# A change to a kernel

A Trainium2 kernel in Tile. Each change is traced through the code before it is run; then its result is given, and at the end why.

## The inputs

From the reference program:

~~~python
D_MODEL = 1024
BATCH = 1
SEQ = 1024
DEPTH = 1
D_MIX = 2 * D_MODEL
D_SSM = D_MIX // 2
SSM_HEAD_DIM = 64
SSM_HEADS = D_SSM // SSM_HEAD_DIM
SSM_GROUPS = 2
SSM_HEADS_PER_GROUP = SSM_HEADS // SSM_GROUPS
D_STATE = 128
D_CONV = 5
CHUNK = 128
D_XBC = D_SSM + 2 * SSM_GROUPS * D_STATE
D_ATTN = D_MIX - D_SSM
ATTN_HEADS = 8
ATTN_HEAD_DIM = D_ATTN // ATTN_HEADS // 2
ATTN_V_DIM = 2 * ATTN_HEAD_DIM
Q_BLOCK = 128
D_IN_PROJ = D_SSM + D_XBC + 2 * SSM_HEADS + 4 * D_ATTN
ALPHA = (2.0 * DEPTH) ** 0.25
BETA = (8.0 * DEPTH) ** -0.25
LN_EPS = 1e-5
RMS_EPS = 1e-5
kernel_name = "hybrid_ssd_diffattn_deepnorm_encoder"
_first_inputs = setup_inputs
_narrow_inputs = setup_inputs
_drawn_inputs = setup_inputs
~~~

## The kernel

This version passes the check below. Parts that the changes do not touch are left out, as marked.

~~~python
import math
from contextlib import ExitStack
import concourse.bass as bass
import concourse.tile as tile
from concourse import mybir
from concourse.masks import make_identity
from concourse._compat import with_exitstack
F32 = mybir.dt.float32
F32R = mybir.dt.float32r
F16 = mybir.dt.float16
U32 = mybir.dt.uint32
AF = mybir.ActivationFunctionType
ALU = mybir.AluOpType
PSUM = bass.MemoryType.PSUM
DRAM = bass.MemoryType.DRAM
S = 1024
D = 1024
KB = 8
NCH = 8
NB = 52
Z0, X0, DT0 = 0, 1024, 2560
Q0, K0, V0, G0 = 2592, 3616, 4640, 5664
EPS = 1e-5
ALPHA = 2.0 ** 0.25
MARGIN = 0.8
def col_bcast(ap, n):
    return ap.unsqueeze(len(ap.shape)).broadcast_to(list(ap.shape) + [n])
def _tiles(args):
    return [a.tensor.name for a in args if hasattr(a, "tensor")]
def _width(ap):
    n = 1
    for s in ap.shape[1:]:
        n *= s
    return n
class Loom:
    def __init__(self, tc):
        self.tc = tc
        self.free = {}
        self.ready = {}
        self.used = {}
        self.by = {}
        self.busy = {}
        self.held = set()
        self.lanes = []
        self.count = 0
# ... lines 46 to 62 left out
    def slot(self, key, start, cost):
        busy = self.busy.setdefault(key, [])
        i = len(busy)
        while i and busy[i - 1][1] > start:
            i -= 1
        while i < len(busy) and busy[i][0] - start < cost:
            start = max(start, busy[i][1])
            i += 1
        busy.insert(i, (start, start + cost))
        del busy[:-300]
        return start
    def add(self, gen, rank, margin=MARGIN):
        self.lanes.append([0.0, rank, self.count, gen, None, margin])
        self.count += 1
    def run(self, until=None):
        while self.lanes and not (until and until()):
            now = self.free.get("PE", 0.0)
            best = None
            for ln in self.lanes:
                if ln[4] is not None and not ln[4]():
                    continue
                k = (max(ln[0], now), ln[1], ln[2])
                if best is None or k < best[0]:
                    best = (k, ln)
            ln = best[1]
            ln[4] = None
            try:
                w = next(ln[3])
            except StopIteration:
                self.lanes.remove(ln)
                continue
            if w is None:
                ln[0] = 0.0
            elif callable(w):
                ln[0], ln[4] = 0.0, w
            else:
                ln[0] = ln[5] + max(self.ready.get(t, 0.0) for t in _tiles(w if isinstance(w, tuple) else (w,)))
class Engine:
    def __init__(self, loom, engine, key, cost, pinned=False):
        self.loom, self.engine, self.key, self.cost, self.pinned = loom, engine, key, cost, pinned
    def __getattr__(self, op):
        f = getattr(self.engine, op)
        def call(*args, **kw):
            r = f(*args, **kw)
            if self.pinned:
                self.loom.tc.keep_in_program_order(r)
            args = list(args)
            out = kw.pop("out") if "out" in kw else args.pop(0)
            outs = [out] + ([kw.pop("accum_out")] if "accum_out" in kw else [])
            ins = [a for a in args + list(kw.values()) if hasattr(a, "shape")]
            func = next((a for a in args if isinstance(a, AF)), kw.get("op"))
            self.loom.note(self.key, self.cost(op, out, ins, func), _tiles(outs), _tiles(ins))
            return r
        return call
class Pool:
    def __init__(self, loom, pool, under=(), fifo=True):
        self.loom, self.pool, self.rings, self.fifo = loom, pool, {}, fifo
        self.base = max([0.0] + [max(loom.ready.get(t, 0.0), loom.used.get(t, 0.0))
                                 for p in under for ring in p.rings.values() for t in ring])
    def tile(self, shape, dtype, name, tag=None, bufs=1):
        t = self.pool.tile(list(shape), dtype, name=name, tag=tag or name, bufs=bufs)
        ring = self.rings.setdefault(tag or name, [])
        if len(ring) == bufs:
            last = {o: max(self.loom.ready.get(o, 0.0), self.loom.used.get(o, 0.0)) for o in ring}
            old = ring[0] if self.fifo else min(ring, key=lambda o: (o in self.loom.held, last[o]))
            ring.remove(old)
            self.loom.ready[t.name] = last[old]
        else:
            self.loom.ready[t.name] = self.base
        ring.append(t.name)
        return t
def _pe_cost(op, out, ins, func=None):
    n = _width(out)
    if op == "transpose":
        return 0.107
    if ins[0].dtype == F32R:
        return max(0.107, n * 0.000417 + 0.003)
    return max(0.214, n * 0.00167)
def _dve_cost(op, out, ins, func=None):
    n = _width(out)
    if op == "reciprocal":
        return 0.06 + n * 0.0083
    if op in ("bn_stats", "tensor_reduce"):
        return 0.06 + _width(ins[0]) * 0.00105
    fast = op in ("tensor_scalar", "tensor_copy") and ins[0].space != PSUM
    return 0.07 + n * (0.00055 if fast else 0.00105)
_table = {AF.Silu: "silu", AF.Exp: "exp", AF.Ln: "exp"}
def _act_cost(op, out, ins, func=None, state=[None]):
    cost = 0.12 + _width(out) * 0.00083
    table = _table.get(func, state[0])
    if table != state[0]:
        state[0] = table
        cost += 1.3
    return cost
def _pool_cost(op, out, ins, func=None):
    if op == "tensor_scalar":
        return 0.07 + _width(out) * 0.001
    return 0.07 + _width(out) * (0.00225 if func is not ALU.pow else 0.4)
def _dma_cost(op, out, ins, func=None):
    return 0.05 + out.shape[0] * _width(out) * 4 / 300e3
# ... lines 163 to 170 left out
):
    nc = tc.nc
    loom = Loom(tc)
    T = Engine(loom, nc.tensor, "PE", _pe_cost, pinned=True)
    V = Engine(loom, nc.vector, "DVE", _dve_cost)
    A = Engine(loom, nc.scalar, "ACT", _act_cost)
    P = Engine(loom, nc.gpsimd, "POOL", _pool_cost)
    VO = Engine(loom, nc.vector, "DVE", _dve_cost, pinned=True)
    AO = Engine(loom, nc.scalar, "ACT", _act_cost, pinned=True)
    SP = Engine(loom, nc.sync, "DMA", _dma_cost)
    x, out = x[0], out[0]
    w_in, w_out, conv_w = w_in[0], w_out[0], conv_w[0]
    def open_pool(stack, name, under=(), **kw):
        return Pool(loom, stack.enter_context(tc.tile_pool(name=name, bufs=1, **kw)), under, kw.get("space") != PSUM)
    const = open_pool(ctx, "const")
# ... lines 186 to 190 left out
    def bank(shape=(128, 512)):
        return pm.tile(shape, F32, name="bk", bufs=4)
    def dma(dst, src):
        SP.dma_start(dst, src)
    def transpose(dst, src, n=128):
        T.transpose(dst, src, ident[:n, :n])
    ident = const.tile([128, 128], F32, name="ident")
    make_identity(nc, ident)
    ones = const.tile([128, 128], F32, name="ones")
    P.memset(ones, 1.0)
    ones_r = const.tile([128, 128], F32R, name="ones_r")
    V.tensor_copy(ones_r, ones)
    mhalf = const.tile([128, 1], F32, name="mhalf")
    P.memset(mhalf, -0.5)
    dist = const.tile([128, 1920], F16, name="dist")
    cols = const.tile([128, 104], F32, name="cols")
    bro = const.tile([128, 80], F32, name="bro")
    neg_lam = const.tile([128, 1], F32, name="neg_lam")
    c_eg, c_eb, c_cw, c_cb, c_sg, c_sub = 0, 8, 16, 76, 88, 96
    a_log, dt_bias, d_skip = bro[:, 0:32], bro[:, 32:64], bro[:, 64:80]
    mv = [const.tile([128, 2], F32, name=f"mv{b}") for b in range(NCH)]
    rstd = [const.tile([128, 1], F32, name=f"rstd{b}") for b in range(NCH)]
    h_hi = [[hp.tile([128, 512], F32R, name=f"hh{h}_{k}") for k in range(KB)] for h in range(2)]
    h_lo = [[hp.tile([128, 512], F32R, name=f"hl{h}_{k}") for k in range(KB)] for h in range(2)]
    h_done = [0, 0]
    h_used = [0, 0]
    def stage_w(col, i, pool, bufs):
        st = pool.tile([128, 4, 128], F32, name="wst", bufs=bufs)
        return st, w_in[512 * i:512 * i + 512, col:col + 128].rearrange("(k p) n -> p k n", p=128)
    def places_w():
        return [wp.tile([128, 4, 128], F32R, name=n, bufs=4) for n in ("whi", "wlo")]
    def split_w(st, hi, lo, act=A):
        act.copy(hi, st)
        P.tensor_sub(lo, st, hi.bitcast(F32))
        return hi, lo
    class Block:
        def __init__(self, col, evac, when=None, after=None):
            self.col, self.evac, self.when, self.after = col, evac, when, after
            self.w, self.begun = [], 0
            self.pair = self.last = False
# ... lines 231 to 286 left out
    y_dram = [dr.tile([128, 16, 128], F32, name=f"yd{k}") for k in range(8)]
    acs_dr = [dr.tile([16, NCH, 128], F32, name=f"acs_d{d}") for d in range(2)]
    zd = [dr.tile([NCH, 128, 512], F32, name=f"zd{g}") for g in range(2)]
# ... lines 290 to 292 left out
    s_p = open_pool(sx, "s_p", space=PSUM)
    sp = open_pool(sx, "sp")
    late = {}
    def sbank(shape=(128, 512)):
        return s_p.tile(shape, F32, name="sb", bufs=4)
    sel = sp.tile([64, 32], F32, name="sel")
    V.tensor_add(sel, ident[0:64, 0:32], ident[0:64, 32:64])
    dts, acs, nacs, ef, dec, wend = [
        sp.tile([128, 2, NCH, 16], F32, name=n) for n in ("dts", "acs", "nacs", "ef", "dec", "wend")]
    an = sp.tile([128, 32], F32, name="an")
    class Group:
        def __init__(self):
            self.x_done = 0
            self.bc = {}
            self.z_done = 0
            self.fwd = 0
            self.diag = [0, 0]
            self.gate = self.started = 0
            self.prepared = False
            self.q = []
    G = [Group(), Group()]
    conv_turn = [0, 0]
    def conv_block(b, when, dst_of, after):
        hold = {}
        def evac(half, ps):
            if half == 0:
                raw = hold["raw"] = g0p.tile([128, S + 4], F32, name="raw", bufs=2)
                P.memset(raw[:, 0:2], 0.0)
                P.memset(raw[:, S + 2:S + 4], 0.0)
            A.copy(hold["raw"][:, 2 + 512 * half:514 + 512 * half], ps)
        def tap(k):
            return cols[:, c_cw + 12 * k + b:c_cw + 12 * k + b + 1]
# ... lines 325 to 340 left out
        queue.append(Block(X0 + 128 * b, evac, when, lambda: loom.add(conv(), 3)))
    def to_tokens(src, put):
        for half in range(2):
            pt = bank((128, 4, 128))
            yield (src, pt)
            for j in range(4):
                c = 4 * half + j
                transpose(pt[:, j, :], src[:, 128 * c:128 * c + 128])
            put(half, pt)
    def bc_block(g, name, when=None):
        def after(dst):
            G[g].bc[name] = dst
            return
            yield
        conv_block((8 if name == "b" else 10) + g, when,
                   lambda: sp.tile([128, S], F32, name=name + "_ch"), after)
    def x_block(g, j, when=None):
        gr = G[g]
        def dst():
            if j == 0:
                gr.xt = [(late["yl"] if g else g0p).tile([128, 4, 512], F32, name=f"xt{h}")
                         for h in range(2)]
            return g0p.tile([128, S], F32, name="xc")
        def after(xc):
            yield from to_tokens(
                xc, lambda half, pt: A.copy(gr.xt[half][:, :, 128 * j:128 * j + 128], pt))
            gr.x_done += 1
        conv_block(4 * g + j, when, dst, after)
    def z_block(g, j, when=None):
        def evac(half, ps):
            zr = late["sq"].tile([128, 512], F32, name="zr", bufs=2)
            A.copy(zr, ps)
            def tail():
                pt = bank((128, 4, 128))
                yield (zr, pt)
                for i in range(4):
                    transpose(pt[:, i, :], zr[:, 128 * i:128 * i + 128])
                zs = late["sq"].tile([128, 4, 128], F32, name="zs", tag="zr", bufs=2)
                A.activation(zs, pt, AF.Silu)
                dma(zd[g][4 * half:4 * half + 4, :, 128 * j:128 * j + 128].rearrange("c p n -> p c n"), zs)
                G[g].z_done += 1
            loom.add(tail(), 2)
        queue.append(Block(Z0 + 512 * g + 128 * j, evac, when))
    with tc.tile_pool(name="dp", bufs=1) as dp_, tc.tile_pool(name="p0", bufs=1) as p0_:
        dp, p0 = Pool(loom, dp_), Pool(loom, p0_)
        rows = p0.tile([128, 128], F32, name="rows")
        P.memset(rows, 0.0)
        P.iota(dist, pattern=[[-1, 1920]], base=896, channel_multiplier=1,
               allow_small_or_imprecise_dtypes=True)
        up = dp.tile([128, 128], F32, name="up")
        low = dp.tile([128, 128], F32, name="low")
        up_i = sp.tile([128, 128], U32, name="up_i")
        wd = dp.tile([128, KB, 32], F32, name="wd")
        wd2 = dp.tile([128, KB, 64], F32R, name="wd2")
        dtc = dp.tile([64, S], F32, name="dtc")
        sm = [dp.tile([128, 2, NCH, 16], F32, name=f"sm{i}") for i in range(4)]
        xn = {}
        def load_x(b):
            xn[b] = p0.tile([128, D], F32, name="xb", bufs=8)
            dma(xn[b], x[128 * b:128 * b + 128, :])
        nmr = [p0.tile([128, 1], F32, name=f"nmr{b}") for b in range(NCH)]
        def row_stats(b):
            st = p0.tile([128, 2, 6], F32, name="st", bufs=4)
            for j in range(2):
                VO.bn_stats(st[:, j, :], xn[b][:, 512 * j:512 * j + 512])
            VO.bn_aggr(mv[b], st)
            ve = p0.tile([128, 1], F32, name="ve", bufs=4)
            P.tensor_scalar(ve, mv[b][:, 1:2], EPS, 1.0, op0=ALU.add, op1=ALU.mult)
            P.tensor_tensor(rstd[b], ve, mhalf, op=ALU.pow)
            P.tensor_scalar(nmr[b], mv[b][:, 0:1], rstd[b], -1.0, op0=ALU.mult, op1=ALU.mult)
        def row_norm(b, eng, t=slice(0, D)):
            if eng is VO:
                VO.tensor_scalar(xn[b][:, t], xn[b][:, t], mv[b][:, 0:1], rstd[b],
                                 op0=ALU.subtract, op1=ALU.mult)
            else:
                AO.activation(xn[b][:, t], xn[b][:, t], AF.Identity, scale=rstd[b], bias=nmr[b])
        def load_rows():
            for r, src in ((c_eg, ln_emb_g), (c_eb, ln_emb_b)):
                dma(rows[r:r + 8, :], src.rearrange("(k p) -> k p", p=128))
            for r, src in ((c_cb, conv_b[0]), (c_sg, ssm_norm_g[0]), (c_sub, subln_g[0])):
                n = src.shape[0] // 128
                dma(rows[r:r + n, :], src.rearrange("(k p) -> k p", p=128))
            dma(rows[c_cw:c_cw + 60, :], conv_w.rearrange("t (k p) -> (t k) p", p=128))
        def to_channels():
            for half in range(2):
                for kk in range(0, KB, 4):
                    pts = [sbank() for _ in range(4)]
                    for js in ((0, 1, 2), (3,)):
                        for k in range(kk, kk + 4):
# ... lines 430 to 436 left out
                            t = p0.tile([128, 512], F32, name="ht", bufs=4)
# ... lines 438 to 457 left out
        def lambdas():
            lq = dp.tile([128, 4, 64], F32, name="lq")
            for i, src in enumerate((lambda_q1, lambda_k1, lambda_q2, lambda_k2)):
                dma(lq[:, i, :], src[0].partition_broadcast(128))
            lp = dp.tile([128, 2, 64], F32, name="lp")
            ls = dp.tile([128, 2], F32, name="ls2")
            V.tensor_mul(lp[:, 0, :], lq[:, 0, :], lq[:, 1, :])
            V.tensor_mul(lp[:, 1, :], lq[:, 2, :], lq[:, 3, :])
            V.tensor_reduce(ls, lp, axis=mybir.AxisListType.X, op=ALU.add)
            A.activation(ls, ls, AF.Exp)
            V.tensor_sub(ls[:, 0:1], ls[:, 0:1], ls[:, 1:2])
            V.tensor_scalar(neg_lam, ls[:, 0:1], 0.8 - 0.6, -1.0, op0=ALU.add, op1=ALU.mult)
        def steps_lane():
            for half in range(2):
                ps = bank()
                for k in range(KB):
# ... lines 474 to 476 left out
                    T.matmul(ps[0:64], wd2[:, k, :], h_hi[half][k], start=(k == 0), stop=False)
                    T.matmul(ps[0:64], wd2[:, k, :], h_lo[half][k], start=False, stop=(k == KB - 1))
                A.copy(dtc[:, 512 * half:512 * half + 512], ps[0:64])
            P.affine_select(out=up, in_=ones, pattern=[[1, 128]], compare_op=ALU.is_ge,
                            fill=0.0, base=0, channel_multiplier=-1)
            P.affine_select(out=low, in_=ones, pattern=[[-1, 128]], compare_op=ALU.is_ge,
                            fill=0.0, base=0, channel_multiplier=1)
            VO.tensor_copy(up_i, up)
            for i, src in enumerate((A_log_fwd, A_log_bwd, dt_bias_fwd, dt_bias_bwd, D_skip)):
                dma(bro[:, 16 * i:16 * i + 16], src[0].partition_broadcast(128))
            lambdas()
            pt = bank()
            yield (dtc, pt)
            for c in range(NCH):
                T.matmul(pt[:, 32 * c:32 * c + 32], dtc[:, 128 * c:128 * c + 128], sel,
                         start=True, stop=True)
            u, e, z, p = sm
            for d in range(2):
# ... lines 495 to 535 left out
            row = dp.tile([128, 2, 128], F32, name="acs_row")
            V.tensor_copy(row, pt[:, 0:256].rearrange("p (d l) -> p d l", d=2))
            for d in range(2):
                for c in range(NCH):
                    dma(acs_dr[d][:, c, :], row[16 * c:16 * c + 16, d, :])
            late["steps"] = True
        for name in ("b", "c"):
            bc_block(0, name)
        load_x(0)
        load_x(1)
        load_rows()
        load_x(2)
        load_x(3)
        dma(wd, w_in[:, DT0:DT0 + 32].rearrange("(k p) n -> p k n", p=128))
        queue[0].pair = True
        first = []
        for i in range(2):
            for b in queue[:2]:
                st, src = stage_w(b.col, i, p0, 4)
                dma(st, src)
                first.append((b, st))
        for b in range(4, 8):
            load_x(b)
        row_stats(0)
        row_stats(1)
        row_norm(0, AO)
        ptc = bank()
        transpose(ptc[:, 0:128], rows)
        row_norm(1, AO)
        row_stats(2)
        row_stats(3)
        row_norm(2, AO)
        AO.copy(cols, ptc[:, 0:104])
        row_norm(3, VO, slice(0, 512))
        row_norm(3, AO, slice(512, D))
        AO.copy(wd2[:, :, 0:32], wd)
        VO.tensor_sub(wd2[:, :, 32:64], wd, wd2[:, :, 0:32].bitcast(F32))
        for b, st in first[:2]:
            b.w.append(split_w(st, *places_w(), act=AO))
        first = first[2:]
        loom.add(to_channels(), 1)
# ... lines 577 to 582 left out
    yl = late["yl"] = open_pool(sx, "yl", (dp, p0))
    sq = late["sq"] = open_pool(sx, "sq", (dp, p0))
    def ssd(g):
        gr = G[g]
        hs = slice(8 * g, 8 * g + 8)
        cb = []
        env = {}
        def heads(t):
            return t.rearrange("p (h e) -> p h e", h=8)
        def states():
            yield lambda: gr.x_done == 4 and len(gr.bc) == 2
            xt, b_ch, c_ch = gr.xt, gr.bc["b"], gr.bc["c"]
            b_tok = yl.tile([128, NCH, 128], F32, name="b_tok")
            yt = env["yt"] = [yl.tile([128, 4, 512], F32, name=f"yt{h}") for h in range(2)]
            H = [yl.tile([128, 512], F32, name=f"H{d}") for d in range(2)]
            yield from to_tokens(b_ch, lambda half, pt: A.copy(b_tok[:, 4 * half:4 * half + 4, :], pt))
            dg = yl.tile([128, NCH], F32, name="dg")
            dc = yl.tile([128, NCH, 8], F32, name="dc")
            for half in range(2):
                pt = bank((128, 4, 128))
                yield (c_ch, pt)
                for j in range(4):
                    t = slice(128 * (4 * half + j), 128 * (4 * half + j) + 128)
                    T.matmul(pt[:, j, :], b_ch[:, t], c_ch[:, t], start=True, stop=True)
                m = yl.tile([128, 4, 128], F32, name="cb", bufs=2)
                A.copy(m, pt)
                cb.append(m)
                tm = sq.tile([128, 4, 128], F32, name="tmd", tag="tm", bufs=2)
                V.tensor_mul(tm, pt, ident.unsqueeze(1).broadcast_to([128, 4, 128]))
                V.tensor_reduce(dg[:, 4 * half:4 * half + 4], tm, axis=mybir.AxisListType.X, op=ALU.add)
            gr.prepared = True
            V.tensor_mul(dc, dts[:, 1, :, hs], col_bcast(dg, 8))
            V.tensor_add(dc, dc, d_skip[:, hs].unsqueeze(1).broadcast_to([128, NCH, 8]))
            def start_y(c, eng):
                eng.tensor_mul(heads(yt[c // 4][:, c % 4, :]), heads(xt[c // 4][:, c % 4, :]),
                               col_bcast(dc[:, c, :], 64))
                gr.started += 1
            for c in range(7, 3, -1):
                start_y(c, V if c % 2 else P)
            for d in (1, 0):
                order = range(NCH) if d == 0 else range(NCH - 1, -1, -1)
                for i, c in enumerate(order):
                    xc, yc = xt[c // 4][:, c % 4, :], yt[c // 4][:, c % 4, :]
                    if d == 1 and c < 4:
                        start_y(c, V if c % 2 else P)
                    if i < NCH - 1:
                        xw = sq.tile([128, 512], F32, name="xw", bufs=2)
                        V.tensor_mul(heads(xw), heads(xc), col_bcast(wend[:, d, c, hs], 64))
                    if i > 0:
                        po = sbank()
                        yield (H[d], po)
                        T.matmul(po, c_ch[:, 128 * c:128 * c + 128], H[d], start=True, stop=True)
                        efc = col_bcast(ef[:, d, c, hs], 64)
                        if i < NCH - 1:
                            P.tensor_mul(heads(H[d]), heads(H[d]), col_bcast(dec[:, d, c, hs], 64))
                        tm = sq.tile([128, 512], F32, name="tm", tag="tm", bufs=2)
                        V.tensor_mul(heads(tm), heads(po), efc)
                        P.tensor_add(yc, yc, tm)
                    if i < NCH - 1:
                        pss = sbank()
                        yield (xw, pss)
                        T.matmul(pss, b_tok[:, c, :], xw, start=True, stop=True)
                        if i == 0:
                            A.copy(H[d], pss)
                        else:
                            yield (H[d], pss)
                            V.tensor_add(H[d], H[d], pss)
                    gr.fwd += 1 - d
        order = [(1, h) for h in range(4)] + [(0, h) for h in range(8)] + [(1, h) for h in range(4, 8)]
        def maps():
            loaded = []
            def load():
                half, h = order[len(loaded)]
                t = [sq.tile([128, 4, 128], F32, name="t1", bufs=2),
                     sq.tile([128, 4, 128], F32, name="t2", bufs=3)]
                for d in range(2):
                    dma(t[d], acs_dr[d][8 * g + h:8 * g + h + 1, 4 * half:4 * half + 4, :]
                        .rearrange("o c l -> (o c) l").partition_broadcast(128))
                loaded.append(t)
            yield lambda: late.get("sq") is not None
            load()
            yield lambda: len(cb) == 2
            for n, (half, h) in enumerate(order):
                yield lambda: sum(gr.diag) + 2 > n
                if n + 1 < len(order):
                    load()
                cs = slice(4 * half, 4 * half + 4)
                hh = 8 * g + h
                t1, t2 = loaded[n]
                yield (t1, t2)
                for j in range(4):
                    A.activation(t1[:, j, :], t1[:, j, :], AF.Identity,
                                 bias=nacs[:, 0, 4 * half + j, hh:hh + 1])
                V.tensor_add(t2, t2, col_bcast(nacs[:, 1, cs, hh], 128))
                yield t1
                V.copy_predicated(t2, up_i.unsqueeze(1).broadcast_to([128, 4, 128]), t1)
                A.activation(t2, t2, AF.Exp)
                gr.q.append((half, h, t2))
        def diag():
            for _ in order:
                yield lambda: bool(gr.q)
                half, h, t2 = gr.q.pop(0)
                yield lambda: gr.started >= (4 if half else 8)
                yield t2
                V.tensor_mul(t2, t2, cb[half])
                py = bank((128, 4, 64))
                yield (t2, py)
                for j in range(4):
                    T.matmul(py[:, j, :], t2[:, j, :], gr.xt[half][:, j, 64 * h:64 * h + 64],
                             start=True, stop=True)
                yo = env["yt"][half][:, :, 64 * h:64 * h + 64]
                V.tensor_add(yo, yo, py)
                gr.diag[half] += 1
        def gate():
            gz = {}
            def load(c):
                gz[c] = sq.tile([128, 512], F32, name="gz", bufs=2)
                dma(gz[c], zd[g][c])
            yield lambda: gr.z_done == 8
            load(0)
            load(1)
            for c in range(NCH):
                half = c // 4
                yield lambda: gr.diag[half] == 8 and gr.fwd > c
                y = env["yt"][half][:, c % 4, :]
                ms = sq.tile([128, 1], F32, name="ms", bufs=2)
                V.tensor_mul(y, y, gz[c])
                A.activation(gz[c], y, AF.Square, accum_out=ms)
                if c + 2 < NCH:
                    load(c + 2)
                V.tensor_scalar(ms, ms, 1.0 / 512, EPS, op0=ALU.mult, op1=ALU.add)
                P.tensor_tensor(ms, ms, mhalf, op=ALU.pow)
                yield ms
                V.tensor_scalar(y, y, ms, None, op0=ALU.mult)
                pt = bank((128, 4, 128))
                yield (y, pt)
                for b in range(4):
                    transpose(pt[:, b, :], y[:, 128 * b:128 * b + 128])
                ys = sq.tile([128, 4, 128], F32, name="ys", tag="tm", bufs=2)
                V.tensor_mul(ys, pt, col_bcast(cols[:, c_sg + 4 * g:c_sg + 4 * g + 4], 128))
                dma(y_dram[c][:, 4 * g:4 * g + 4, :], ys)
                gr.gate += 1
        for rank, lane in enumerate((states, diag, maps, gate)):
            loom.add(lane(), 4 + rank / 8)
    for j in range(4):
        z_block(0, j)
    for j in range(4):
        x_block(1, j)
    bc_block(1, "b", lambda: G[0].prepared)
    bc_block(1, "c", lambda: G[0].fwd == NCH)
    for j in range(4):
        z_block(1, j)
    ssd(0)
    loom.run(lambda: G[0].gate == NCH and G[1].x_done == 4 and len(G[1].bc) == 2)
# ... lines 737 to 741 left out
    def exp_table():
        tc.keep_in_program_order(nc.scalar.preload_act_table_set("natural_log_exp_and_others"))
    class Head:
        def __init__(self, h):
            self.pool = lambda: ep if h % 2 == 0 else att["op"]
            self.q, self.k, self.v, self.g = [], 0, 0, 0
            self.scored = self.summed = self.done = 0
    heads_ = [Head(h) for h in range(8)]
    def free_since(h, what, n):
        if h == 0 and what != "done":
            return None
        if h < 2:
            return lambda: state["open"]
        return lambda: getattr(heads_[h - 2], what) == n
    def proj_q(h):
        H = heads_[h]
        sc = 0.125 * 2.0 ** (h + 1)
        def evac(half, ps):
            q = H.pool().tile([128, 2, 512], F32R, name="q", bufs=2)
            for m in range(2):
                a, b = slice(64 * m, 64 * m + 64), slice(64 - 64 * m, 128 - 64 * m)
                A.activation(q[a, m, :], ps[a], AF.Copy, scale=sc)
                V.scalar_tensor_tensor(q[b, m, :], ps[a], sc, q[a, m, :].bitcast(F32),
                                       op0=ALU.mult, op1=ALU.subtract)
            H.q.append(q)
        queue.append(Block(Q0 + 128 * h, evac, free_since(h, "scored", 8)))
    def proj_k(h):
        H = heads_[h]
        def evac(half, ps):
            if half == 0:
                H.kk = H.pool().tile([128, 2, S], F32R, name="kk")
                H.kl = H.pool().tile([128, S], F32R, name="kl")
            t = slice(512 * half, 512 * half + 512)
            for m in range(2):
                a, b = slice(64 * m, 64 * m + 64), slice(64 - 64 * m, 128 - 64 * m)
                A.copy(H.kk[a, m, t], ps[a])
                V.tensor_sub(H.kl[a, t], ps[a], H.kk[a, m, t].bitcast(F32))
                dma(H.kk[b, m, t].bitcast(F32), H.kk[a, m, t].bitcast(F32))
            H.k += 1
        queue.append(Block(K0 + 128 * h, evac, free_since(h, "scored", 8)))
    def proj_v(h):
        H = heads_[h]
        def evac(half, ps):
            if half == 0:
                H.vh = H.pool().tile([128, NCH, 128], F32R, name="vh")
                H.vl = H.pool().tile([128, NCH, 128], F32R, name="vl")
            vc = (att["ap"] if h else late["sq"]).tile([128, 512], F32, name="vc", tag="zr", bufs=2)
            A.copy(vc, ps)
            def tail():
                pt = bank((128, 4, 128))
                yield (vc, pt)
                for j in range(4):
                    transpose(pt[:, j, :], vc[:, 128 * j:128 * j + 128])
                t = slice(4 * half, 4 * half + 4)
                A.copy(H.vh[:, t, :], pt)
                V.tensor_sub(H.vl[:, t, :], pt, H.vh[:, t, :].bitcast(F32))
                H.v += 1
            loom.add(tail(), 3)
        queue.append(Block(V0 + 128 * h, evac, free_since(h, "summed", 4)))
    def proj_g(h):
        H = heads_[h]
        def evac(half, ps):
            if half == 0:
                H.gate = att["ap"].tile([128, S], F32, name="gate", bufs=2)
            A.copy(H.gate[:, 512 * half:512 * half + 512], ps)
            if half == 1:
                A.activation(H.gate, H.gate, AF.Silu)
                exp_table()
                H.g = 1
        queue.append(Block(G0 + 128 * h, evac, free_since(h, "done", 2)))
    def project_head(h):
        for f in (proj_q, proj_k, proj_v, proj_g):
            f(h)
# ... lines 815 to 822 left out
    sub8 = ap.tile([128, 1], F32, name="sub8")
# ... lines 824 to 827 left out
    def scores():
        for h, H in enumerate(heads_):
            m_h = 2.0 ** -(h + 1)
            for tb in range(8):
                yield lambda: len(H.q) > tb // 4 and H.k == 2
                yield lambda: count["s"] - count["t"] < 2
                nm = ap.tile([128, 2], F32, name="nm", bufs=2)
                ls = ap.tile([128, 2], F32, name="ls", bufs=2)
# ... lines 836 to 839 left out
                for m in range(2):
                    sc.append(a_s.tile([128, S], F32, name="sc", bufs=2))
# ... lines 842 to 848 left out
                for m in range(2):
                    p = ap.tile([128, S], F32, name=f"p{m}", bufs=2)
# ... lines 851 to 860 left out
    def combine():
        for _ in range(64):
# ... lines 863 to 865 left out
            rs = ap.tile([128, 2], F32, name="rs", bufs=2)
# ... lines 867 to 875 left out
    def values():
        for _ in range(64):
            yield lambda: bool(maps_)
            H, tb, w = maps_.pop(0)
            if tb % 2 == 0:
                wh = ap.tile([128, NCH, 256], F32R, name="wh")
                wl = ap.tile([128, NCH, 256], F32R, name="wl")
# ... lines 883 to 897 left out
            if tb % 4 == 1:
                H.o = ap.tile([128, 512], F32, name="o", bufs=2)
# ... lines 900 to 910 left out
    def finish(H, o, half):
        h = heads_.index(H)
        osq = ap.tile([128, 512], F32, name="osq")
        A.activation(osq, o, AF.Square)
        hi = ap.tile([128, 512], F32R, name="osh", tag="rt")
        lo = ap.tile([128, 512], F32R, name="osl", tag="msq")
# ... lines 917 to 920 left out
        T.matmul(pms, ones_r, hi, start=True, stop=False)
        T.matmul(pms, ones_r, lo, start=False, stop=True)
        rt = ap.tile([128, 512], F32, name="rt")
        ms = ap.tile([128, 512], F32, name="msq")
        V.tensor_scalar(ms, pms, 1.0 / 128, EPS, op0=ALU.mult, op1=ALU.add)
        A.activation(rt, ms, AF.Ln)
        A.activation(rt, rt, AF.Exp, scale=-0.5)
# ... lines 928 to 935 left out
        V.scalar_tensor_tensor(o, o, sub8, rt, op0=ALU.mult, op1=ALU.mult)
# ... lines 937 to 944 left out
    NE = 5
    last = heads_[7]
    def late_rows():
        for tag, shape, bufs, when in (
# ... lines 949 to 958 left out
            t = ap.tile([128] + list(shape), F32R, name="or", tag=tag, bufs=bufs)
            for i in range(shape[0] // 2):
                yield t[:, 2 * i, :], t[:, 2 * i + 1, :]
    def early_rows():
        for i in range(16):
            half, j = i // 8, i % 8
            yield lambda: h_used[half] > j
            yield tuple(hp.tile([128, 512], F32R, name=f"o{c}{i}", tag=f"h{c}{half}_{j}") for c in "hl")
    wo = [[] for _ in range(16)]
    def rows_out():
        yield lambda: h_used[0] > 0
        order = [(k, n) for k in range(16) for n in range(2)]
        sts = []
        def load():
            k, n = order[len(sts)]
            sts.append(ap.tile([128, 512], F32, name="ws", bufs=3))
            dma(sts[-1], w_out[128 * k:128 * k + 128, 512 * n:512 * n + 512])
# ... lines 976 to 993 left out
    def y_out():
        for tb, part in units:
# ... lines 996 to 1000 left out
            for i in range(2):
                st = wp.tile([128, 4, 128], F32, name="ys", tag="wst", bufs=2)
                dma(st, y_dram[tb][:, 8 * part + 4 * i:8 * part + 4 * i + 4, :])
                hi = wp.tile([128, 4, 128], F32R, name="oyh", tag="whi", bufs=4)
                lo = wp.tile([128, 4, 128], F32R, name="oyl", tag="wlo", bufs=4)
# ... lines 1006 to 1012 left out
    def residuals():
        yield lambda: "pool" in res
        for n, src in (("g", ln_emb_g), ("b", ln_emb_b)):
            res[n] = res["pool"].tile([128, D], F32, name=n + "_e")
# ... lines 1017 to 1019 left out
        for tb in range(8):
# ... lines 1021 to 1026 left out
            nmr = ap.tile([128, 1], F32, name="nmr", bufs=2)
            V.scalar_tensor_tensor(nmr, mv[tb][:, 0:1], -1.0, rstd[tb], op0=ALU.mult, op1=ALU.mult)
            for n, t in enumerate(halves):
                if tb < NE:
                    xr.append(res["pool"].tile([128, 512], F32, name=f"xr{tb}_{n}"))
                else:
                    tag, bufs = late[2 * (tb - NE) + n]
                    xr.append(ap.tile([128, 512], F32, name="xr", tag=tag, bufs=bufs))
# ... lines 1035 to 1039 left out
        for n, src in (("g", ln_g[0]), ("b", ln_b[0])):
            res[n + "o"] = res["pool"].tile([128, D], F32, name=n + "_o", tag=n + "_e")
            dma(res[n + "o"], src.partition_broadcast(128))
    def norm_out(tb, xr, po, final):
        st = ap.tile([128, 2, 6], F32, name="bst", bufs=2)
        om = ap.tile([128, 4], F32, name="om", bufs=2)
# ... lines 1046 to 1065 left out
    def project_out():
        acc = {}
        for tb, part in units:
            final = (tb, part) == units[-1]
            if tb not in acc:
                if tb > NE and part == 0:
                    yield lambda: last.scored == 8
                    t = a_s.tile([128, S], F32, name="sc", bufs=2)
# ... lines 1074 to 1112 left out
_INS = ["x", "ln_emb_g", "ln_emb_b", "w_in", "conv_w", "conv_b", "A_log_fwd", "A_log_bwd",
        "dt_bias_fwd", "dt_bias_bwd", "D_skip", "ssm_norm_g", "lambda_q1", "lambda_k1",
        "lambda_q2", "lambda_k2", "subln_g", "w_out", "ln_g", "ln_b"]
def kernel(**inputs):
# ... lines 1117 to 1121 left out
    for name in _INS:
        a = _np.ascontiguousarray(inputs[name])
        arrays[f"in_{name}_dram"] = a
        args.append(nc.dram_tensor(f"in_{name}_dram", a.shape, mybir.dt.from_np(a.dtype),
                                   kind="ExternalInput").ap())
    args.append(nc.dram_tensor("out_0_dram", (1, S, D), F32, kind="ExternalOutput").ap())
# ... lines 1128 to 1132 left out
~~~

## The check

Each version is built for the chip and then run in the instruction-level simulator with its race detector on. The run must end, and the outputs must be finite and agree with the reference within bounds. A version can fail by a data race, a semaphore race, a deadlock, NaN or inf, wrong values, a read of memory that it has not written, or a refusal by the build. The simulator fills memory that was never written with NaN and refuses most reads of bytes that still belong to an earlier tile. Tile gives a tile its slot at its first write; tiles of one tag take their slots in the order in which the code first writes them, while other ready work may be reordered; a deadlock over slots is found when the kernel is built.

## Change 1, to the kernel above

~~~diff
--- before.py
+++ after.py
@@ -18,6 +18,7 @@
 KB = 8
 NCH = 8
 NB = 52
+ZB = 0
 Z0, X0, DT0 = 0, 1024, 2560
 Q0, K0, V0, G0 = 2592, 3616, 4640, 5664
 EPS = 1e-5
@@ -196,18 +197,14 @@
         T.transpose(dst, src, ident[:n, :n])
     ident = const.tile([128, 128], F32, name="ident")
     make_identity(nc, ident)
-    ones = const.tile([128, 128], F32, name="ones")
-    P.memset(ones, 1.0)
     ones_r = const.tile([128, 128], F32R, name="ones_r")
-    V.tensor_copy(ones_r, ones)
     mhalf = const.tile([128, 1], F32, name="mhalf")
     P.memset(mhalf, -0.5)
     dist = const.tile([128, 1920], F16, name="dist")
     cols = const.tile([128, 104], F32, name="cols")
-    bro = const.tile([128, 80], F32, name="bro")
+    d_skip = const.tile([128, 16], F32, name="d_skip")
     neg_lam = const.tile([128, 1], F32, name="neg_lam")
     c_eg, c_eb, c_cw, c_cb, c_sg, c_sub = 0, 8, 16, 76, 88, 96
-    a_log, dt_bias, d_skip = bro[:, 0:32], bro[:, 32:64], bro[:, 64:80]
     mv = [const.tile([128, 2], F32, name=f"mv{b}") for b in range(NCH)]
     rstd = [const.tile([128, 1], F32, name=f"rstd{b}") for b in range(NCH)]
     h_hi = [[hp.tile([128, 512], F32R, name=f"hh{h}_{k}") for k in range(KB)] for h in range(2)]
@@ -295,11 +292,8 @@
     late = {}
     def sbank(shape=(128, 512)):
         return s_p.tile(shape, F32, name="sb", bufs=4)
-    sel = sp.tile([64, 32], F32, name="sel")
-    V.tensor_add(sel, ident[0:64, 0:32], ident[0:64, 32:64])
-    dts, acs, nacs, ef, dec, wend = [
-        sp.tile([128, 2, NCH, 16], F32, name=n) for n in ("dts", "acs", "nacs", "ef", "dec", "wend")]
-    an = sp.tile([128, 32], F32, name="an")
+    dts, nacs, ef, dec, wend = [
+        sp.tile([128, 2, NCH, 16], F32, name=n) for n in ("dts", "nacs", "ef", "dec", "wend")]
     class Group:
         def __init__(self):
             self.x_done = 0
@@ -387,12 +381,21 @@
         P.memset(rows, 0.0)
         P.iota(dist, pattern=[[-1, 1920]], base=896, channel_multiplier=1,
                allow_small_or_imprecise_dtypes=True)
+        ones = dp.tile([128, 128], F32, name="ones")
+        P.memset(ones, 1.0)
+        V.tensor_copy(ones_r, ones)
         up = dp.tile([128, 128], F32, name="up")
         low = dp.tile([128, 128], F32, name="low")
         up_i = sp.tile([128, 128], U32, name="up_i")
+        bro = dp.tile([128, 64], F32, name="bro")
+        a_log, dt_bias = bro[:, 0:32], bro[:, 32:64]
+        sel = dp.tile([64, 32], F32, name="sel")
+        V.tensor_add(sel, ident[0:64, 0:32], ident[0:64, 32:64])
+        an = dp.tile([128, 32], F32, name="an")
         wd = dp.tile([128, KB, 32], F32, name="wd")
         wd2 = dp.tile([128, KB, 64], F32R, name="wd2")
         dtc = dp.tile([64, S], F32, name="dtc")
+        acs = dp.tile([128, 2, NCH, 16], F32, name="acs")
         sm = [dp.tile([128, 2, NCH, 16], F32, name=f"sm{i}") for i in range(4)]
         xn = {}
         def load_x(b):
@@ -482,8 +485,9 @@
             P.affine_select(out=low, in_=ones, pattern=[[-1, 128]], compare_op=ALU.is_ge,
                             fill=0.0, base=0, channel_multiplier=1)
             VO.tensor_copy(up_i, up)
-            for i, src in enumerate((A_log_fwd, A_log_bwd, dt_bias_fwd, dt_bias_bwd, D_skip)):
+            for i, src in enumerate((A_log_fwd, A_log_bwd, dt_bias_fwd, dt_bias_bwd)):
                 dma(bro[:, 16 * i:16 * i + 16], src[0].partition_broadcast(128))
+            dma(d_skip, D_skip[0].partition_broadcast(128))
             lambdas()
             pt = bank()
             yield (dtc, pt)
@@ -592,10 +596,8 @@
         def states():
             yield lambda: gr.x_done == 4 and len(gr.bc) == 2
             xt, b_ch, c_ch = gr.xt, gr.bc["b"], gr.bc["c"]
-            b_tok = yl.tile([128, NCH, 128], F32, name="b_tok")
             yt = env["yt"] = [yl.tile([128, 4, 512], F32, name=f"yt{h}") for h in range(2)]
-            H = [yl.tile([128, 512], F32, name=f"H{d}") for d in range(2)]
-            yield from to_tokens(b_ch, lambda half, pt: A.copy(b_tok[:, 4 * half:4 * half + 4, :], pt))
+            H = yl.tile([128, 512], F32, name="H")
             dg = yl.tile([128, NCH], F32, name="dg")
             dc = yl.tile([128, NCH, 8], F32, name="dc")
             for half in range(2):
@@ -610,6 +612,29 @@
                 tm = sq.tile([128, 4, 128], F32, name="tmd", tag="tm", bufs=2)
                 V.tensor_mul(tm, pt, ident.unsqueeze(1).broadcast_to([128, 4, 128]))
                 V.tensor_reduce(dg[:, 4 * half:4 * half + 4], tm, axis=mybir.AxisListType.X, op=ALU.add)
+            b_hi = yl.tile([128, NCH, 128], F32R, name="b_hi")
+            pts = []
+            for half in range(2):
+                pt = bank((128, 4, 128))
+                loom.held.add(pt.name)
+                pts.append(pt)
+                yield (b_ch, pt)
+                for j in range(4):
+                    c = 4 * half + j
+                    transpose(pt[:, j, :], b_ch[:, 128 * c:128 * c + 128])
+                A.copy(b_hi[:, 4 * half:4 * half + 4, :], pt)
+            b_lo = sp.tile([128, NCH, 128], F32R, name="b_lo", tag="b_ch")
+            for half in range(2):
+                cs = slice(4 * half, 4 * half + 4)
+                V.tensor_sub(b_lo[:, cs, :], pts[half], b_hi[:, cs, :].bitcast(F32))
+                loom.held.remove(pts[half].name)
+            c_hi, c_lo = [yl.tile([128, S], F32R, name=n) for n in ("c_hi", "c_lo")]
+            for half in (1, 0):
+                t = slice(512 * half, 512 * half + 512)
+                A.copy(c_hi[:, t], c_ch[:, t])
+                P.tensor_sub(c_lo[:, t], c_ch[:, t], c_hi[:, t].bitcast(F32))
+            Hs = sp.tile([128, 2, 512], F32R, name="Hs", tag="c_ch")
+            Hh, Hl = Hs[:, 0, :], Hs[:, 1, :]
             gr.prepared = True
             V.tensor_mul(dc, dts[:, 1, :, hs], col_bcast(dg, 8))
             V.tensor_add(dc, dc, d_skip[:, hs].unsqueeze(1).broadcast_to([128, NCH, 8]))
@@ -626,27 +651,36 @@
                     if d == 1 and c < 4:
                         start_y(c, V if c % 2 else P)
                     if i < NCH - 1:
-                        xw = sq.tile([128, 512], F32, name="xw", bufs=2)
+                        xw = sq.tile([128, 512], F32, name="xw")
+                        xh, xl = [sq.tile([128, 512], F32R, name=n, bufs=1) for n in ("xh", "xl")]
                         V.tensor_mul(heads(xw), heads(xc), col_bcast(wend[:, d, c, hs], 64))
+                        A.copy(xh, xw)
+                        V.tensor_sub(xl, xw, xh.bitcast(F32))
                     if i > 0:
                         po = sbank()
-                        yield (H[d], po)
-                        T.matmul(po, c_ch[:, 128 * c:128 * c + 128], H[d], start=True, stop=True)
+                        t = slice(128 * c, 128 * c + 128)
+                        yield (Hs, c_lo, po)
+                        T.matmul(po, c_hi[:, t], Hh, start=True, stop=False)
+                        T.matmul(po, c_lo[:, t], Hh, start=False, stop=False)
+                        T.matmul(po, c_hi[:, t], Hl, start=False, stop=True)
                         efc = col_bcast(ef[:, d, c, hs], 64)
-                        if i < NCH - 1:
-                            P.tensor_mul(heads(H[d]), heads(H[d]), col_bcast(dec[:, d, c, hs], 64))
                         tm = sq.tile([128, 512], F32, name="tm", tag="tm", bufs=2)
                         V.tensor_mul(heads(tm), heads(po), efc)
                         P.tensor_add(yc, yc, tm)
                     if i < NCH - 1:
                         pss = sbank()
-                        yield (xw, pss)
-                        T.matmul(pss, b_tok[:, c, :], xw, start=True, stop=True)
+                        yield (xl, b_lo, pss)
+                        T.matmul(pss, b_hi[:, c, :], xh, start=True, stop=False)
+                        T.matmul(pss, b_lo[:, c, :], xh, start=False, stop=False)
+                        T.matmul(pss, b_hi[:, c, :], xl, start=False, stop=True)
                         if i == 0:
-                            A.copy(H[d], pss)
+                            A.copy(H, pss)
                         else:
-                            yield (H[d], pss)
-                            V.tensor_add(H[d], H[d], pss)
+                            V.tensor_add(H, H, pss)
+                        A.copy(Hh, H)
+                        V.tensor_sub(Hl, H, Hh.bitcast(F32))
+                        if i < NCH - 2:
+                            P.tensor_mul(heads(H), heads(H), col_bcast(dec[:, d, order[i + 1], hs], 64))
                     gr.fwd += 1 - d
         order = [(1, h) for h in range(4)] + [(0, h) for h in range(8)] + [(1, h) for h in range(4, 8)]
         def maps():
@@ -670,13 +704,20 @@
                 hh = 8 * g + h
                 t1, t2 = loaded[n]
                 yield (t1, t2)
-                for j in range(4):
-                    A.activation(t1[:, j, :], t1[:, j, :], AF.Identity,
-                                 bias=nacs[:, 0, 4 * half + j, hh:hh + 1])
-                V.tensor_add(t2, t2, col_bcast(nacs[:, 1, cs, hh], 128))
-                yield t1
-                V.copy_predicated(t2, up_i.unsqueeze(1).broadcast_to([128, 4, 128]), t1)
-                A.activation(t2, t2, AF.Exp)
+                if n % 4:
+                    for d, t in enumerate((t1, t2)):
+                        for j in range(4):
+                            A.activation(t[:, j, :], t[:, j, :], AF.Exp,
+                                         bias=nacs[:, d, 4 * half + j, hh:hh + 1])
+                    V.copy_predicated(t2, up_i.unsqueeze(1).broadcast_to([128, 4, 128]), t1)
+                else:
+                    for j in range(4):
+                        A.activation(t1[:, j, :], t1[:, j, :], AF.Identity,
+                                     bias=nacs[:, 0, 4 * half + j, hh:hh + 1])
+                    V.tensor_add(t2, t2, col_bcast(nacs[:, 1, cs, hh], 128))
+                    yield t1
+                    V.copy_predicated(t2, up_i.unsqueeze(1).broadcast_to([128, 4, 128]), t1)
+                    A.activation(t2, t2, AF.Exp)
                 gr.q.append((half, h, t2))
         def diag():
             for _ in order:
@@ -696,24 +737,27 @@
         def gate():
             gz = {}
             def load(c):
-                gz[c] = sq.tile([128, 512], F32, name="gz", bufs=2)
+                gz[c] = sq.tile([128, 512], F32, name="gz", tag=(["gz"] * 5 + ["xw", "xh", "xl"])[c])
                 dma(gz[c], zd[g][c])
             yield lambda: gr.z_done == 8
             load(0)
-            load(1)
             for c in range(NCH):
                 half = c // 4
+                if c == 4:
+                    yield lambda: gr.fwd == NCH
+                    for i in range(5, 8):
+                        load(i)
                 yield lambda: gr.diag[half] == 8 and gr.fwd > c
                 y = env["yt"][half][:, c % 4, :]
                 ms = sq.tile([128, 1], F32, name="ms", bufs=2)
                 V.tensor_mul(y, y, gz[c])
                 A.activation(gz[c], y, AF.Square, accum_out=ms)
-                if c + 2 < NCH:
-                    load(c + 2)
+                if c < 4:
+                    load(c + 1)
                 V.tensor_scalar(ms, ms, 1.0 / 512, EPS, op0=ALU.mult, op1=ALU.add)
                 P.tensor_tensor(ms, ms, mhalf, op=ALU.pow)
                 yield ms
-                V.tensor_scalar(y, y, ms, None, op0=ALU.mult)
+                A.activation(y, y, AF.Copy, scale=ms)
                 pt = bank((128, 4, 128))
                 yield (y, pt)
                 for b in range(4):
@@ -728,9 +772,11 @@
         z_block(0, j)
     for j in range(4):
         x_block(1, j)
-    bc_block(1, "b", lambda: G[0].prepared)
-    bc_block(1, "c", lambda: G[0].fwd == NCH)
-    for j in range(4):
+    for j in range(ZB):
+        z_block(1, j)
+    bc_block(1, "b", lambda: G[0].fwd == NCH)
+    bc_block(1, "c")
+    for j in range(ZB, 4):
         z_block(1, j)
     ssd(0)
     loom.run(lambda: G[0].gate == NCH and G[1].x_done == 4 and len(G[1].bc) == 2)
~~~

### Trace

1. Hunks in order.
- `ZB = 0`: all four `z_block(1, j)` stay after the `bc_block(1, ...)` calls.
- `const`: `ones` and `bro` leave; `d_skip` becomes its own [128,16] tile.
- `sp`: `sel`, `acs`, `an` leave.
- `dp`: gains `ones`, `bro` [128,64], `sel`, `an`, `acs`; `ones_r` is copied here.
- `steps_lane`: four DMAs into `bro`, one into `d_skip`.
- `states`: `b_tok` goes; one `H`; new `b_hi`, `c_hi`, `c_lo` in `yl`; `b_lo` in `sp` tag `b_ch`; `Hs` in `sp` tag `c_ch`; two held `bk` banks.
- Recurrence: `xw` bufs 1, new `xh`, `xl` in `sq`; three F32R matmuls per group; decay moved.
- `maps`: for `n % 4` nonzero, Exp with bias on `t1` and `t2`, then `copy_predicated`.
- `gate`: `gz` tags `gz` (five times), `xw`, `xh`, `xl`, bufs 1; `y` scaled on ScalarE.
- Queue: `bc_block(1, "b")` waits for `G[0].fwd == NCH`; `"c"` follows with no condition.

2. Moved tiles. Is any read before its write or after `dp` closes? `ones` is set before `steps_lane` reads it in `affine_select`. `d_skip` is DMA-written in `steps_lane` and read in `states`. The printed `ssd` reads `dts`, `nacs`, `ef`, `dec`, `wend`, `up_i`, which all stay in `sp`. Readers of `acs`, `an`, `a_log` lie in the omitted part of `steps_lane`, inside the `dp` block. No printed line reads them later.

3. Space, bytes per partition.
- `yl`: before `b_tok` 4096 + two `H` 4096 = 8192; now `H` 2048 + `b_hi`, `c_hi`, `c_lo` 12288 = 14336, +6144.
- `sq`: `xw` 4096 to 2048, `xh`, `xl` +4096, `gz` 4096 to 2048: net 0.
- `sp`: minus `sel` 128, `acs` 1024, `an` 128 = −1280. `b_lo` (8×128×4) and `Hs` (2×512×4) are 4096 each, equal to `b_ch` and `c_ch`.
- `const`: −512 − 320 + 64 = −768.
Net in the SSD phase is about +4096. The total cannot be formed from the printed pools, so a refusal for space stays possible.

4. Tag `b_ch`, one slot. Is `b_lo` written while `b_ch` is still needed? Readers of `b_ch` are the C·B matmuls and the eight transposes, all before `V.tensor_sub(b_lo...)`. That instruction reads `pts[half]` and `b_hi`, not `b_ch`, so it does not wait on itself. The two held banks leave two of four `bk` slots to other lanes until the subtractions run, and those depend on earlier work of `states`: the C·B matmuls, the transposes and the copies into `b_hi`. Closed.

5. Tag `c_ch`, one slot. `Hs` is first written by `A.copy(Hh, H)` at d=1, i=0. The last readers of `c_ch` are the `c_hi`/`c_lo` splits above it. The recurrence now reads only `c_hi`, `c_lo`. Group 1's `b_ch` and `c_ch` are written after `G[0].fwd == NCH`; the last reads of `b_lo` (d=0, i=6) and `Hs` (d=0, i=7) are traced by then. Whether the `"c"` block can pass the gated `"b"` block is decided in omitted queue lines.

6. Recurrence values. Old: at trip i, read H, multiply by `dec[c_i]`, add `pss_i`. New, d=0: i=0 sets H=pss0, splits, scales by `dec[1]`; i=1 reads the unscaled split, adds pss1, splits, scales by `dec[2]`; i=5 scales by `dec[6]`; i=6 adds and splits without scaling; i=7 only reads. This matches the old sequence. `order` in `states` is the local range, so for d=1 `order[1]` is 6. At d=0, i=0, `A.copy(H, pss)` overwrites the d=1 state. `V.tensor_add(H, H, pss)` has one PSUM input. Each matmul group starts with `start=True` on a fresh `sb` bank of 512 fp32. The dropped lo·lo term is second order.

7. `gate` slots. `gz[0]`..`gz[4]` share one slot; `load(c + 1)` follows the Square on `gz[c]`, its last access. `gz[5..7]` take `xw`, `xh`, `xl` after `gr.fwd == NCH`, when the last `xw` of that group is traced. Group 1's `states` needs these slots only after group 0's gate releases them, which depends on group 0 alone. `A.activation(y, y, AF.Copy, scale=ms)` passes a [128,1] pointer as scale; the Trainium skill, "ScalarE: Activation LUTs", allows scale as a per-partition pointer. Copy gets special operand handling in the compiler, a small open build risk.

8. `maps`, new branch. What are `t1`, `t2` before the Exp? Each holds `acs_dr[d]` of a head, row broadcast over partitions: element [p, l] is acs[l]. With bias `nacs[p]`, the argument is acs[l] + nacs[p]. `up` keeps elements with l − p ≥ 0, so `t1` is used there and `t2` elsewhere. The old path selected first and ran Exp only on the selected, decaying arguments. The new path runs Exp on the whole 128×128 block of both tiles, for n = 1, 2, 3, 5, 6, 7, ..., 15: twelve of sixteen maps per group.

9. Size of the unselected argument. `acs` is by name and use a cumulative sum of dt·A inside a chunk; on the selected side the difference is a non-positive decay sum. On the other side, `t1[p=127, l=0]` has about the negative of that: the positive sum of dt·|A| over 127 tokens. fp32 Exp overflows above about 88.7, so a mean dt·|A| above 0.7 per token gives inf. dt comes from a projection of layer-normed rows plus `dt_bias`, over 32 head-directions and 8 chunks. The input draw and the build of `nacs` are left out; `nacs` may carry a ln(dt) term, since `diag` applies no dt, which shifts the argument only slightly. The `_narrow_inputs` and `_drawn_inputs` names suggest a redrawn input set. For fast-decaying heads the sum exceeds 88.7 plausibly.

10. Does the inf reach the output? `V.copy_predicated(t2, up_i..., t1)` overwrites the upper triangle of `t2`, exactly its overflowing side, with the finite side of `t1`. The overflowing side of `t1` is never copied. After it, `t2` is finite, and `V.tensor_mul(t2, t2, cb[half])` sees no inf. So the outputs would be right; the inf exists only as the Exp output in `t1`, `t2` and as an operand of `copy_predicated`. The check counts NaN or inf on the way as a failure, and this is such a value if the argument passes 88.7.

11. Weighing. No slot cycle, race or arithmetic fault was found in steps 2 and 4–7. A build refusal (space +4096 bytes, Copy with pointer scale) would come first but is only possible. The strongest fault is the unmasked Exp of steps 8–10, independent of schedule but dependent on input size. If the sums stay below 88.7, the version passes, with `Hs` over `c_ch` as the riskiest access, closed by the `G[0].fwd == NCH` condition. The forecast is an inf on the way in `maps`.

Verdict before the run: it produces NaN or inf (chance of passing: 40 in 100).

### Result

The version produced NaN or inf.

~~~text
NonfiniteError: dt.float32@t1_1794_set:[[512, 128], [1, 128]]_acted has 623 nonfinite elements, 3.802490234375%
~~~

## Trying a fix

Steps 8 to 10 found this. The message's `t1_1794` is one 128×128 slice `t1[:, j, :]`; 623 of 16384 is its 3.80249%. A repair must select before `AF.Exp`, yet can keep both biases on ScalarE, as the new branch intended.

~~~diff
--- before.py
+++ after.py
@@ -708,7 +708,8 @@
                     for d, t in enumerate((t1, t2)):
                         for j in range(4):
-                            A.activation(t[:, j, :], t[:, j, :], AF.Exp,
+                            A.activation(t[:, j, :], t[:, j, :], AF.Identity,
                                          bias=nacs[:, d, 4 * half + j, hh:hh + 1])
                     V.copy_predicated(t2, up_i.unsqueeze(1).broadcast_to([128, 4, 128]), t1)
+                    A.activation(t2, t2, AF.Exp)
                 else:
                     for j in range(4):
~~~

Both tiles now hold finite sums until `copy_predicated` has picked the decaying side, and only that side reaches `AF.Exp`, as in the `else` branch. Each of the twelve maps per group gains one ScalarE instruction; no tile or byte is added. The first run stopped at this value, so a hidden fault in the split recurrence, in `gate` or in the reused slots could still show. The traced slot order speaks against one. Chance of passing: 85 in 100.

The patched version passed the check.

The run confirms that, with selection ahead of Exp, the whole changed kernel passes the check; it was not run on a chip. The patch cures the fault: the overflowing exponentials are never computed. It gives up the fused bias and Exp, so each of the twelve maps takes nine ScalarE instructions instead of eight, but keeps both biases on ScalarE. No other printed line shows the same slip. The hunks were not tested one by one. Selecting before `AF.Exp` is one repair, not the only one as "must" had it: a cap on the argument below 88.7 would also keep the inf away.

## Why change 1 failed

The deciding rule comes from the message: a nonfinite result of `A.activation` stops the run, even if it is later discarded. Before the change, every map selected first and ran `AF.Exp` only on `t2`, so no discarded difference was ever exponentiated.

By the code, only the checker objects: selected entries have the same arguments on both paths. A chip run of the failing version: not run.

The trace in hindsight. Step 8 decided it, and step 9 set the threshold, 88.7 / 127 ≈ 0.7 per token. Step 9 guessed the input size and the contents of `nacs`; the message bears out the overflow. Step 10's "outputs would be right" was not run on the failing version. Steps 2 and 5 rested on left-out lines of `steps_lane` and the queue. Step 11 called `Hs` over `c_ch` closed by `G[0].fwd == NCH`, which is more than the printed lines show: `bc_block(1, "c")` has no condition of its own, and step 5 had left that point open. The build doubts of steps 3 and 7 (+4096 bytes, Copy with pointer scale) are settled, since the version built and ran. The patched version keeps those lines and the shared `b_ch`, `c_ch` and `gz` slots, and it passed.

To carry over. When a change moves an Exp ahead of a triangular select or mask, work out the largest argument on the discarded side: a cumulative decay difference changes sign there and can pass 88.7, and the check rejects the inf even though the select would drop it.
